# A change to a kernel

A Trainium2 kernel in raw Bass. Each change is traced through the code before it is run; then its result is given, and at the end why.

## The inputs

From the reference program:

~~~python
D_MODEL = 1024
BATCH = 1
SEQ = 512
DEPTH = 1
PLE_DIM = 256
D_MIX = D_MODEL
W_GRP = D_MIX // 4
N_HEADS_GRP = 4
HEAD_DIM = W_GRP // N_HEADS_GRP
GMLP_CHUNK = 128
RGLRU_CONV = 4
RGLRU_C = 8.0
HGRN_CHUNK = 64
POOL_WINDOWS = (2, 4, 8, 16)
D_FF = 2816
FFN_CONV = 3
EPS = 1e-6
COLS_A = 2 * W_GRP
COLS_B = 2 * W_GRP
COLS_C = 4 * W_GRP
COLS_D = W_GRP
OFF_B = COLS_A
OFF_C = OFF_B + COLS_B
OFF_D = OFF_C + COLS_C
D_PROJ = OFF_D + COLS_D
DEPTH_2 = 2
HEAD_DIM_2 = 64
ATTN_Q_HEADS = 8
ATTN_KV_HEADS = 2
ATTN_GROUP = ATTN_Q_HEADS // ATTN_KV_HEADS
ATTN_WIDTH = ATTN_Q_HEADS * HEAD_DIM_2
ATTN_KV_WIDTH = ATTN_KV_HEADS * HEAD_DIM_2
WINDOW = 128
ATTN_BLOCK = 128
RWKV_HEADS = 8
RWKV_WIDTH = RWKV_HEADS * HEAD_DIM_2
DECAY_LORA = 64
ICLR_LORA = 64
GATE_LORA = 128
RWKV_SIZES = (RWKV_WIDTH, RWKV_WIDTH, RWKV_WIDTH, DECAY_LORA, ICLR_LORA, GATE_LORA)
RWKV_COLS = sum(RWKV_SIZES)
RWKV_LN_EPS = 64e-5
RET_HEADS = 8
RET_WIDTH = RET_HEADS * HEAD_DIM_2
RET_CHUNK = 128
def setup_inputs(seed=0):
    out = dict(first_inputs(seed))
    for name, value in second_inputs(seed + 1).items():
        if name != "x":
            out[name + "_2"] = value
    return out
def setup_inputs(seed=0):
    import zlib
    import numpy as np
    out = dict(_drawn_inputs(seed))
    spreads = {}
    factors = {'a_ln_g': 8.0,
     'a_ln_b': 7.787,
     'b_ba': 8.0,
     'b_bx': 8.0,
     'c_norm_g': 5.286,
     'norm2_g': 2.71,
     'norm3_g': 26.327,
     'attn_q_norm_g_2': 8.0,
     'attn_k_norm_g_2': 8.0,
     'attn_sinks_2': 147.906,
     'rwkv_w2_2': 8.0,
     'rwkv_a0_2': 3.614,
     'rwkv_k_k_2': 7.183,
     'rwkv_k_a_2': 5.912,
     'rwkv_lnx_g_2': 6.065,
     'rwkv_lnx_b_2': 5.984,
     'norm2_g_2': 2.706}
    for name, (base, spread) in spreads.items():
        noise = np.random.default_rng([zlib.crc32(name.encode()), seed]).standard_normal(out[name].shape)
        drawn = base * np.exp(spread * noise) if base else spread * noise
        out[name] = jnp.asarray(drawn.astype(out[name].dtype))
    for name, factor in factors.items():
        out[name] = (out[name] * factor).astype(out[name].dtype)
    return out
~~~

## The kernel

This version passes the check below. Parts that the changes do not touch are left out, as marked.

~~~python
from contextlib import ExitStack
import numpy as np
import concourse.bass as bass
from concourse import mybir
F32, F32R, U32 = mybir.dt.float32, mybir.dt.float32r, mybir.dt.uint32
ACT, ALU = mybir.ActivationFunctionType, mybir.AluOpType
AX = mybir.AxisListType
P = 128
T = 512
NT = T // P
D = 1024
DC = D // P
# ... lines 13 to 20 left out
B1_IN, X_OUT, O_PAIRS, PE_PAIRS = 9, 4, 24, 8
FFN_PAIRS = sum(PARTS) + X_OUT * len(PARTS)
B1_PAIRS = B1_IN + 2 * X_OUT + FFN_PAIRS + PE_PAIRS
# ... lines 24 to 58 left out
    lev = [(i[:, None] // (2 * m) == i[None, :] // (2 * m)) & (i[:, None] % (2 * m) < m) & (i[None, :] % (2 * m) >= m)
           for m in (1, 2, 4, 8, 16, 32, 64)]
# ... lines 61 to 80 left out
def build(nc, dram, out):
    ctx = ExitStack()
    with ctx:
# ... lines 84 to 132 left out
        z_at, _ = place("z_at", (6, T), offset=rw_at + 2 * C4)
# ... lines 134 to 170 left out
        an = {}
        for name, shape in (("v", (2, P)), ("s", (2, 4, 2 * P)), ("pT", (8, 2, P)), ("o", (4, P)), ("mx", (8,)),
                            ("nm", (8,)), ("sum", (8,)), ("es", (8,))):
            an[name], _ = place("an_" + name, shape)
        at[0] = max(end_rt, at[0])
        an["k"], _ = place("an_k", (2, P + T))
        assert at[0] <= 229376, at[0]
        at[0] = mixer
        an["rs"], _ = place("an_rs", (4, T))
        an["sq"], _ = place("an_sq", (5, T))
        assert at[0] <= end_rt, at[0]
        acc = [ctx.enter_context(nc.psum_tensor(f"acc{s}", [P, T], F32)) for s in range(2)]
        bank = [ctx.enter_context(nc.psum_tensor(f"bank{s}", [P, T], F32)) for s in range(6)]
# ... lines 184 to 194 left out
        y_ready, x_in, squared = sem("y_ready"), [sem(f"x_in{c}") for c in range(DC)], sem("squared")
# ... lines 196 to 203 left out
        s2 = {n: sem("rw_" + n) for n in (
            "z", "lora_in", "wa", "sig", "kks", "L", "exp", "nrm_in", "nrm", "rn", "root", "kh", "ops", "tr", "tok",
            "sc", "scev", "g1", "tl", "y", "yi", "g", "xt", "gev", "w", "wev", "au", "auev", "tq", "tev", "qev", "dd", "y0", "st",
            "yo", "gd", "ysq", "yvar", "yroot", "gate", "done")}
        s3 = {n: sem("rt_" + n) for n in (
            "z", "sw", "vT", "rot", "sc", "st", "ktr", "kz", "vt", "o", "rev", "osb", "osum", "root", "silu", "done")}
        s4 = {n: sem("an_" + n) for n in (
            "sq", "ss", "root", "kn", "kc", "sc", "mx", "p", "pn", "pT", "pTe", "o", "done")}
# ... lines 212 to 225 left out
        def _(sp):
# ... lines 227 to 246 left out
            load(B1_IN - 2, ("w1_in", "w1_in"), I + 2, from_pair=2); I += B1_IN
# ... lines 248 to 253 left out
            load(PE_PAIRS, ("w1_pg", "w1_pe"), I); I += PE_PAIRS
            with sp.Fori(0, LAYERS) as l:
# ... lines 256 to 261 left out
                sp.wait_ge(s2["done"], l * NT + NT)
# ... lines 263 to 275 left out
        def _(pool):
# ... lines 277 to 301 left out
            split(B1_IN, (DC, DC), 0)
# ... lines 303 to 309 left out
            split_pair((4, 4), B1_IN)
# ... lines 311 to 317 left out
            split_pair((4, 4), B1_IN + 1)
# ... lines 319 to 333 left out
            split_pair((4, 4), B1_IN + 2)
# ... lines 335 to 352 left out
            split_pair((4, 4), B1_IN + 3)
            split(X_OUT, (4, 4), B1_IN + X_OUT)
            I = ffn_split(B1_IN + 2 * X_OUT)
            split(PE_PAIRS, (DC, 2), I)
# ... lines 357 to 390 left out
        def _(pe):
# ... lines 392 to 396 left out
            def slot(s, I, a, chunks, early=False):
                hi, lo = a
                if early:
                    pe.wait_ge(w_half[s], I + 1)
                else:
                    pe.wait_ge(w_split[s], I + 2)
                pe.wait_ge(acc_free[s], I + 1)
                pe.sem_inc(pe_turn, 1)
                n = len(chunks)
                for m, v in ((0, hi), (0, lo), (1, hi)):
                    w = (w_hi, w_lo)[m]
                    if early and m == 1:
                        pe.wait_ge(w_split[s], I + 2)
                        pe.sem_inc(pe_turn, 1)
                    for k, c in enumerate(chunks):
                        last = mm(acc[s][:], w[:, s, k * P:(k + 1) * P], v[:, c, :], v is hi and m == 0 and k == 0, m == 1 and k == n - 1)
                    if v is lo:
                        last.then_inc(hi_done[s], 1)
                last.then_inc(slot_done[s], 1)
# ... lines 416 to 429 left out
            def normed(pairs, I, count, stat):
                late(0, I, xg, full, xg_ready, count)
                stats(stat)
                slot(1, I, xg, full)
# ... lines 434 to 439 left out
            def hid_slots(I, n, count, ahead=0):
                if not ahead:
                    late(0, I, hid, range(n), hid_ready, count)
                    slot(1, I, hid, range(n))
# ... lines 444 to 462 left out
            def slots(pairs, I0, a, chunks):
                with pe.Fori(0, pairs) as i:
                    for s in range(2):
                        slot(s, I0 + i, a, chunks)
            xg, hid, yy, em = (xg_hi, xg_lo), (hid_hi, hid_lo), (y_hi, y_lo), (emb_hi, emb_lo)
            y1, y2, four = (y1_hi, y1_lo), (y2_hi, y2_lo), range(4)
# ... lines 469 to 487 left out
            slot(1, 0, xg, full)
            def pair(i):
                for s in range(2):
                    slot(s, i, xg, full)
# ... lines 492 to 521 left out
            pair(7)
            itok = z[:, 16:18, :].rearrange("p (s t) c -> p s (t c)", s=1)[:, 0, :].rearrange("p (n c) -> p n c", n=NT)
            count = 0
            for lev in range(8):
                pe.wait_ge(s1["qk"], lev + 1)
                for half in range(2):
                    if count >= 12:
                        pe.wait_ge(s1["sca"], count - 11)
                    elif count >= 2:
                        pe.wait_ge(s1["scev"], count - 1)
                    elif count == 0:
                        pe.wait_ge(s1["gel"], 1)
                    for tile in range(2):
                        for j in range(2):
                            for p in range(2):
                                sl = slice((2 * half + tile) * P, (2 * half + tile + 1) * P)
                                r = slice(p * HD, (p + 1) * HD)
                                kk, qq = (m1[("tc", "th")[lev % 2]], m1[("tb", "tg")[lev % 2]]) if lev < 7 else (m1["te"], z[:, 6:8, :])
                                last = mm(bank[2 * (count % 2) + p][:, (2 * tile + j) * P:(2 * tile + j + 1) * P],
                                          kk[r, j, sl], qq[r, j, sl], True, True)
                    last.then_inc(s1["sc"], 1)
                    count += 1
                if lev == 0:
                    pe.wait_ge(s1["z"], 7)
# ... lines 546 to 556 stand in the diff
                    for n in range(NT - 1):
                        for j in range(2):
# ... lines 559 to 564 stand in the diff
                        for j in range(2):
                            last = mm(bank[4 + n // 2][:, (2 * (n % 2) + j) * P:(2 * (n % 2) + j + 1) * P], states(n)[:, j * P:(j + 1) * P],
                                      itok[:, n, j * P:(j + 1) * P], True, True)
                    last.then_inc(s1["kv"], 1)
            pe.wait_ge(s1["st"], NT - 1)
            pe.wait_ge(s1["qe"], 1)
            for j in range(2):
                for n in range(1, NT):
                    sl = slice(n * P, (n + 1) * P)
                    mm(bank[4 + j][:, sl], states(n - 1)[:, j * P:(j + 1) * P], z[:, 14 + j, sl], n == 1, False, True)
            pe.wait_ge(s1["scev"], 12)
            pe.wait_ge(s1["sca"], 4)
            for j in range(2):
                for n in range(NT):
                    for p in range(2):
                        h = 2 * j + p
                        last = mm(bank[4 + j][p * HD:(p + 1) * HD, n * P:(n + 1) * P], itok[:, n, h * HD:(h + 1) * HD],
                                  att[:, n // 2, p, 2 * (n % 2) + j, :], False, True, True)
                last.then_inc(s1["os"], 1)
            pe.wait_ge(s1["pool"], 1)
            for j in range(2):
                last = mm(bank[2 + j][:], K["dw"][:, j, :], z[:, 12 + j, :], True, True)
            last.then_inc(s1["dwy"], 1)
            for j in range(2):
# ... lines 589 to 591 left out
            late(0, B1_IN + X_OUT, yy, rest, y_ready, 4, (2, 3, 0, 1))
            slot(1, B1_IN + X_OUT, yy, rest)
            slots(X_OUT - 1, B1_IN + X_OUT + 1, yy, rest)
            I = feed_forward(B1_IN + 2 * X_OUT, 0, DC, 2, 10)
            late(0, I, xg, full, xg_ready, 2 * DC)
            stats(3)
            slot(1, I, em, range(2))
            with pe.Fori(1, PE_PAIRS) as i:
                slot(0, I + i, xg, full, early=True)
                slot(1, I + i, em, range(2), early=True)
            stats(4)
            with pe.Fori(0, LAYERS) as l:
                I = B1_PAIRS + l * LAYER_PAIRS
                def after(name, j, k, per):
                    pe.wait_ge(s2[name], l * 4 * per + j * per + k)
                    pe.sem_inc(pe_turn, 1)
# ... lines 608 to 776 left out
                slot(1, I, xg, full)
                with pe.Fori(1, 3) as i:
                    for s in range(2):
                        slot(s, I + i, xg, full)
# ... lines 781 to 785 left out
                with pe.Fori(3, 6) as i:
                    for s in range(2):
                        slot(s, I + i, xg, full)
                for k in range(3, -1, -1):
                    sums(0, k)
                with pe.Fori(6, RW_PAIRS) as i:
                    for s in range(2):
                        slot(s, I + i, xg, full)
# ... lines 794 to 797 left out
                def query_sums(i):
                    pe.wait_ge(s4["sq"], AT_PAIRS * l + i + 1)
                    pe.sem_inc(pe_turn, 1)
                    for c in range(2 * i, 2 * i + 2):
                        last = head_sums(bank[c][:], an["sq"][:, c, :])
                    last.then_inc(s4["ss"], 1)
                def key_sums():
                    pe.wait_ge(s4["sq"], AT_PAIRS * l + AT_PAIRS)
                    pe.sem_inc(pe_turn, 1)
                    head_sums(bank[4][:], an["sq"][:, 4, :])
                    for n in range(NT):
                        last = nc.tensor.transpose(bank[5][:, n * P:(n + 1) * P], z_at[:, 5, n * P:(n + 1) * P], K["ident"][:])
                    last.then_inc(s4["ss"], 1)
                slot(0, I, xg, full)
                slot(1, I, xg, full)
                variance(3)
                slot(0, I + 1, xg, full)
                slot(1, I + 1, xg, full)
                query_sums(0)
                slot(0, I + 2, xg, full)
                after("done", 3, 1, 1)
                query_sums(1)
                slot(1, I + 2, xg, full)
                I = I + AT_PAIRS
                pe.wait_ge(s4["root"], AT_PAIRS * l + 1)
                pe.sem_inc(pe_turn, 1)
                pe.wait_ge(s2["done"], l * NT + NT)
# ... lines 825 to 828 left out
                def after(sems, name, n, k=1, per=1):
                    pe.wait_ge(sems[name], (l * NT + n) * per + k)
                    pe.sem_inc(pe_turn, 1)
# ... lines 832 to 835 left out
                def values(n):
                    if n == 0:
                        pe.wait_ge(s4["root"], AT_PAIRS * l + AT_PAIRS)
# ... lines 839 to 842 left out
                def attend(n):
                    after(s4, "kc", n)
                    for j in range(4):
                        for p in range(2):
                            r = slice(p * HD, (p + 1) * HD)
                            last = mm(bank[2 * p + j // 2][:, (j % 2) * 2 * P:(j % 2 + 1) * 2 * P], z_at[r, j, n * P:(n + 1) * P],
                                      an["k"][r, j // 2, n * P:(n + 2) * P], True, True)
                    last.then_inc(s4["sc"], 1)
                rotate(0)
                for n in range(NT):
# ... lines 853 to 858 left out
                    else:
                        slot(0, F, xg, full)
# ... lines 861 to 870 left out
                    slot(1, F, y1, four)
# ... lines 872 to 884 left out
                    slot(0, F + 1, xg, full)
                    after(s3, "osb", n)
                    head_sums(bank[4][:], rt["sq"][:].rearrange("p a b -> p (a b)")).then_inc(s3["osum"], 1)
                    if n < NT - 1:
                        rotate(n + 1)
                        values(n + 1)
                    else:
                        after(s3, "rev", NT)
                        attend(0)
                    slot(1, F + 1, y1, four)
                I = O + 2 * NT
                for n in range(NT):
                    F = I + 2 * n
                    slot(0, F, xg, full)
                    if n == 0:
                        pe.wait_ge(s3["done"], l * NT + NT)
                        pe.sem_inc(pe_turn, 1)
                    slot(1, F, y2, four)
                    slot(0, F + 1, xg, full)
                    for p in range(2):
                        after(s4, "pn", n, p + 1, 2)
                        for j in range(4):
                            for b in range(2):
                                last = nc.tensor.transpose(bank[2 * p + j // 2][:, (2 * (j % 2) + b) * P:(2 * (j % 2) + b + 1) * P],
                                                           an["s"][:, p, j, b * P:(b + 1) * P], K["ident"][:])
                        last.then_inc(s4["pT"], 1)
                    slot(1, F + 1, y2, four)
# ... lines 912 to 917 stand in the diff
                        for b in range(2):
                            last = mm(bank[4][p * HD:(p + 1) * HD, j * P:(j + 1) * P], an["v"][:, b, kv * HD:(kv + 1) * HD],
                                      an["pT"][:, 4 * p + j, b, :], b == 0, b == 1)
                    last.then_inc(s4["o"], 1)
                I = I + 2 * NT
                slot(0, I, xg, full)
                pe.wait_ge(s4["done"], l * NT + NT)
                pe.sem_inc(pe_turn, 1)
                slot(1, I, y1, four)
                with pe.Fori(1, DC) as j:
                    slot(0, I + j, xg, full)
                    slot(1, I + j, y1, four)
                I = I + DC
                hid0 = FFC + l * (DC + FFC)
                hid_slots(I, DC, hid0); I = I + X_OUT
                feed_forward(I, hid0 + DC, DC * (2 * l + 4), 2 * l + 6)
        @block.vector
        def _(dve):
            v = nc.vector
            for s in range(2):
                dve.sem_inc(acc_free[s], 1)
            def tt(o, a, b, op=ALU.mult):
                return v.tensor_tensor(o, a, b, op)
            def done(s, I):
# ... lines 942 to 953 left out
            def add_to_x(I0, rounds=None, final=False):
                def low_half(j):
                    dve.wait_ge(hi_ready, rounds + j + 1)
                    tt(sumsq[:], sumsq[:], bank[2 + j % 2][:], ALU.add)
                    tt(xg_lo[:, j, :], bank[j % 2][:], bits(xg_hi[:, j, :]), ALU.subtract).then_inc(xg_ready, 1)
                if rounds is not None:
                    v.memset(sumsq[:], 0.0)
                for j in range(DC):
                    done(j % 2, I0 + j // 2)
# ... lines 963 to 966 left out
                    if rounds is not None:
                        dve.sem_inc(x_ready, 1)
                        if j > 0:
                            low_half(j - 1)
                if rounds is not None:
                    dve.drain()
                    low_half(DC - 1)
            def scaled(s, I, dst):
                done(s, I)
# ... lines 976 to 1129 left out
            def decays(lev):
                m, e = 1 << lev, m1[("ta", "tf")[lev % 2]]
                for j in range(2):
                    lj = lf[:, j, :].rearrange("p (b m) -> p b m", m=2 * m)
                    tt(e[:, j, :].rearrange("p (b m) -> p b m", m=2 * m), lj, lj[:, :, m - 1:m].to_broadcast([P, T // (2 * m), 2 * m]), ALU.subtract)
                dve.drain()
                dve.sem_inc(s1["ex"], 1)
# ... lines 1137 to 1144 left out
            def chosen(lev):
                for half in range(2):
                    dve.wait_ge(s1["sc"], 2 * lev + half + 1)
                    for p in range(2):
                        v.copy_predicated(att[:, half, p], mid(K["hgmask"][:, lev, :], 4), r3(bank[2 * half + p][:], 4))
                    dve.drain()
                    dve.sem_inc(s1["scev"], 1)
            def added(tiles):
                if 0 in tiles:
                    dve.wait_ge(s1["kv"], 1)
                    ms(z[:, 8:10, :])
                    dve.drain()
                for n in tiles:
                    for j in range(2):
                        for p in range(2):
                            r, c = slice(p * HD, (p + 1) * HD), slice(j * P + p * HD, j * P + (p + 1) * HD)
                            new = bank[4 + n // 2][r, (n % 2) * 2 * P + c.start:(n % 2) * 2 * P + c.stop]
                            if n == 0:
                                v.tensor_copy(states(n)[r, c], new)
                            else:
                                v.scalar_tensor_tensor(states(n)[r, c], states(n - 1)[r, c], sml[r, 56 + 4 * j + n:57 + 4 * j + n], new,
                                                       ALU.mult, ALU.add)
                    dve.drain()
                    dve.sem_inc(s1["st"], 1)
            def partial(i):
                for s in range(2):
                    done(s, B1_IN + i)
                    tt(x[:, 2 * i + s, :], x[:, 2 * i + s, :], acc[s][:], ALU.add).then_inc(acc_free[s], 1)
            decays(0)
# ... lines 1174 to 1198 stand in the diff
                    added(range(1, NT - 1))
            dve.sem_inc(s1["qk"], 1)
            partial(3)
            dve.wait_ge(s1["sca"], 4)
            chosen(7)
            for j in range(2):
                dve.wait_ge(s1["os"], j + 1)
                v.tensor_copy(m1["tb"][:, j, :], bank[4 + j][:])
                dve.drain()
                tt(m1["ta"][:, j, :], m1["tb"][:, j, :], m1["tb"][:, j, :])
                dve.drain()
                dve.sem_inc(s1["osq"], 1)
            dve.wait_ge(s1["dwy"], 1)
            for j in range(2):
                v.tensor_scalar(m1["tg"][:, j, :], bank[2 + j][:], col(U_DS + j), None, ALU.mult)
            dve.drain()
            for j in range(2):
                splitted(y_hi[:, 6 + j, :], y_lo[:, 6 + j, :], m1["tg"][:, j, :]).then_inc(y_ready, 1)
            dve.wait_ge(s1["o"], 1)
            tt(m1["tb"][:], m1["tb"][:], m1["ta"][:])
            dve.drain()
            for j in range(2):
                v.scalar_tensor_tensor(m1["tb"][:, j, :], m1["tb"][:, j, :], col(U_CN + j), z[:, 10 + j, :], ALU.mult, ALU.mult)
            dve.drain()
            for j in range(2):
                splitted(y_hi[:, 4 + j, :], y_lo[:, 4 + j, :], m1["tb"][:, j, :]).then_inc(y_ready, 1)
            dve.drain()
            ms(ffn["pad"][:, :, 0:2])
            add_to_x(B1_IN + X_OUT, DC)
            norm_end(2)
            I, pre = B1_IN + 2 * X_OUT, 0
# ... lines 1230 to 1258 left out
            ms(sumsq[:])
            ms(sumsq_fin)
            dve.drain()
            def embedding_gate(j):
                scaled(0, I + j, ffn["t"][:]).then_inc(acc_free[0], 1)
                dve.drain()
                dve.sem_inc(h_pre, 1)
            def embedding(j):
                dve.wait_ge(h_act, FFC + j + 1)
                done(1, I + j)
                tt(bank[1][:], acc[1][:], ffn["act"][:]).then_inc(acc_free[1], 1)
                dve.drain()
                tt(x[:, j, :], x[:, j, :], bank[1][:], ALU.add)
                dve.drain()
                dve.sem_inc(x_ready, 1)
            def squares(j, count):
                dve.wait_ge(hi_ready, 3 * DC + count)
                tt(sumsq[:], sumsq[:], bank[2 + j % 2][:], ALU.add)
                tt(sumsq_fin, sumsq_fin, bank[4 - 4 * (j % 2)][:], ALU.add)
            def low_half(c, count):
                dve.wait_ge(hi_ready, 3 * DC + count)
                v.scalar_tensor_tensor(xg_lo[:, c, :], x[:, c, :], K["gains"][:, G_L, c:c + 1], bits(xg_hi[:, c, :]),
                                       ALU.mult, ALU.subtract).then_inc(xg_ready, 1)
            for j in range(PE_PAIRS):
# ... lines 1283 to 1292 stand in the diff
            for c in range(2, DC):
                low_half(c, DC + 1 + c)
            dve.wait_ge(root_ready, 4)
            v.tensor_copy(rstd_fin, rstd[:])
            tt(sumsq[:], sumsq_fin, rstd[:])
            dve.drain()
            tt(sumsq[:], sumsq[:], rstd[:])
            dve.drain()
            dve.sem_inc(sumsq_ready, 1)
            vec2 = K["vec2"]
            def pcol(k, n=4):
                return vec2[:, k:k + n]
            with dve.Fori(0, LAYERS) as l:
                I = B1_PAIRS + l * LAYER_PAIRS
                dve.wait_ge(layer_in, load_wait * (1 + len(RWKV)) * (l + 1))
                dve.wait_ge(root_ready, 2 * l + 5)
                tt(rstd[:], rstd[:], rstd_fin)
                dve.drain()
                v.tensor_scalar(rw["stay"][:], pcol(V_MU, 14), -1.0, 1.0, ALU.mult, ALU.add)
                v.scalar_tensor_tensor(rw["centre"][:], K["headones"][:], -1.0 / HD, K["ident"][:], ALU.mult, ALU.add)
                def shifted(i, s, j):
                    h, zj = bank[2 + s], z_rw[:, j, :]
                    scaled(s, I + i, h[:]).then_inc(acc_free[s], 1)
                    dve.drain()
# ... lines 1317 to 1320 left out
                def after(name, j, k, per):
                    dve.wait_ge(s2[name], l * 4 * per + j * per + k)
# ... lines 1323 to 1329 left out
                def decays(j, step):
                    zr, zk = z_rw[:, j, :], z_rw[:, 4 + j, :]
                    if step == 1:
                        after("sig", j, 1, 1)
                        dve.sem_inc(dve_turn, 1)
                        v.tensor_tensor_scan(Lr, K["reset64"][:], eM, 0.0, ALU.mult, ALU.add)
                        dve.drain()
                    elif step == 2:
                        tt(eM, Lr, eM, ALU.subtract)
                        v.tensor_scalar(rw["end"][:], in_chunks(Lr)[:, :, CH - 1], -DECAY, None, ALU.mult)
                        say("L")
                    elif step == 4:
                        after("sig", j, 1, 1)
                        dve.sem_inc(dve_turn, 1)
                        v.tensor_scalar(kp, ra, -1.0, pcol(V_KA + j, 1), ALU.add, ALU.mult)
                        dve.drain()
                    elif step == 5:
                        v.scalar_tensor_tensor(kp, kp, 1.0, zk, ALU.add, ALU.mult)
                        dve.drain()
                    elif step == 6:
                        v.scalar_tensor_tensor(bon, zr, pcol(V_RK + j, 1), kp, ALU.mult, ALU.mult)
                        say("nrm_in")
# ... lines 1352 to 1365 left out
                def low(j):
                    tt(y1_lo[:, j, :], z_rw[:, 4 + j, :], bits(y1_hi[:, j, :]), ALU.subtract)
                    say("done")
# ... lines 1369 to 1373 left out
                def rwkv_pair(j):
# ... lines 1375 to 1418 left out
                    for lev in range(1, 6):
# ... lines 1420 to 1430 left out
                        elif lev == 5:
                            take(0, 1)
                            if j < 3:
                                decays(j + 1, 1)
# ... lines 1435 to 1444 left out
                        elif lev == 4 and j < 3:
                            decays(j + 1, 4)
# ... lines 1447 to 1449 left out
                    if j < 3:
                        for step in (2, 5, 6):
                            decays(j + 1, step)
                    after("dd", j, 1, 7)
                    v.tensor_copy(rw["S"][:, 1, :], bank[2][:, 0:HD])
# ... lines 1455 to 1464 left out
                        v.scalar_tensor_tensor(rw["S"][:, i + 1, :], rw["S"][:, i, :], rw["pc"][:, n, c:c + 1],
                                               bank[2 + c][:, n * HD:(n + 1) * HD], ALU.mult, ALU.add)
# ... lines 1467 to 1473 left out
                for i in range(RW_PAIRS):
# ... lines 1475 to 1480 left out
                    if i == 3:
                        for step in range(1, 3):
                            decays(0, step)
                    if i == 4:
                        for step in range(4, 7):
                            decays(0, step)
# ... lines 1487 to 1490 left out
                ms(an["k"][:, :, 0:P])
                def normalise_queries(i):
                    dve.wait_ge(s4["root"], AT_PAIRS * l + i + 1)
                    for c in (2 * i, 2 * i + 1):
                        v.scalar_tensor_tensor(z_at[:, c, :], z_at[:, c, :], pcol(V_GQ, 1), an["rs"][:, c, :], ALU.mult, ALU.mult)
                for i in range(AT_PAIRS):
                    for s in range(2):
                        scaled(s, I + i, z_at[:, 2 * i + s, :]).then_inc(acc_free[s], 1)
# ... lines 1499 to 1503 left out
                    for c in (2 * i, 2 * i + 1):
                        if c < 5:
                            tt(an["sq"][:, c, :], z_at[:, c, :], z_at[:, c, :])
                    dve.drain()
                    dve.sem_inc(s4["sq"], 1)
# ... lines 1509 to 1515 left out
                def branch(i, first, dst):
                    dve.wait_ge(o_sig, l * O_PAIRS + i + 1)
                    done(1, first + i)
# ... lines 1519 to 1525 left out
                def after(sems, name, n, k=1, per=1):
                    dve.wait_ge(sems[name], (l * NT + n) * per + k)
# ... lines 1528 to 1546 left out
                for n in range(NT):
# ... lines 1548 to 1553 left out
                    dve.wait_ge(s4["root"], AT_PAIRS * l + AT_PAIRS)
                    for kv in (1, 0):
                        r, at_n = slice(kv * HD, (kv + 1) * HD), slice(n * P + P, n * P + 2 * P)
                        v.scalar_tensor_tensor(an["k"][r, kv, at_n], z_at[r, 4, n * P:(n + 1) * P], vec2[r, V_GK:V_GK + 1],
                                               an["k"][r, 0, at_n], ALU.mult, ALU.mult)
                    dve.drain()
                    dve.sem_inc(s4["kn"], 1)
# ... lines 1561 to 1582 left out
                    say(s3, "done")
                ms(an["v"][:])
                dve.drain()
                def attended(n):
                    after(s4, "o", n)
                    v.tensor_copy(an["o"][:], r3(bank[4][:], 4))
                    dve.drain()
                    splitted(tile_of(y1_hi, 0, 4, n), tile_of(y1_lo, 0, 4, n), an["o"][:])
                    say(s4, "done")
                for n in range(NT):
                    def add_branch(k):
                        j = 2 * n + k
                        branch(DC + j, O, ffn["sq"][:])
                        tt(mixed[:, j, :], mixed[:, j, :], ffn["sq"][:], ALU.add)
                        dve.drain()
                    mask = K["atmask"][:, n, :]
                    after(s4, "sc", n)
                    for p in range(2):
                        hs = slice(4 * p, 4 * p + 4)
                        for b in range(2):
                            v.scalar_tensor_tensor(an["s"][:, p, 2 * b:2 * b + 2, :], r3(bank[2 * p + b][:], 2), HD ** -0.5, mid(mask, 2),
                                                   ALU.mult, ALU.add)
                        dve.drain()
                        v.tensor_reduce(an["mx"][:, hs], an["s"][:, p], AX.X, ALU.max)
                        dve.drain()
                        tt(an["mx"][:, hs], an["mx"][:, hs], pcol(V_SINK + 4 * p, 4), ALU.max)
                        dve.drain()
                        v.tensor_scalar(an["nm"][:, hs], an["mx"][:, hs], -1.0, None, ALU.mult)
                        tt(an["es"][:, hs], pcol(V_SINK + 4 * p, 4), an["mx"][:, hs], ALU.subtract)
                        say(s4, "mx")
                        if n == 0 and p == 0:
# ... lines 1614 to 1623 stand in the diff
                        tt(an["sum"][:, hs], an["sum"][:, hs], an["es"][:, hs], ALU.add)
                        dve.drain()
                        v.reciprocal(an["sum"][:, hs], an["sum"][:, hs])
# ... lines 1627 to 1635 stand in the diff
                with dve.Fori(0, DC) as j:
                    gate(2 * DC + j, O)
                    branch(2 * DC + j, O, ffn["h"][:])
                    tt(ffn["h"][:], ffn["h"][:], mixed[:, j, :], ALU.add)
                    dve.drain()
                    splitted(hid_hi[:, j, :], hid_lo[:, j, :], ffn["h"][:]).then_inc(hid_ready, 1)
                I = I + O_PAIRS
                dve.drain()
                add_to_x(I, 5 * DC + 2 * DC * l); I = I + X_OUT
                norm_end(2 * l + 6)
                swiglu(I, FFC + PE_PAIRS + l * FFC, 6 * DC + 2 * DC * l)
                ms(rstd_fin, 1.0)
                dve.drain()
                dve.sem_inc(sumsq_ready, 1)
        @block.scalar
        def _(act):
            def fn(o, i, f, **kw):
                return nc.scalar.activation(o, i, f, **kw)
            def rsqrt(o, sums, n, eps=None):
                if eps is None:
                    fn(o, sums, ACT.Ln)
                else:
                    fn(o, sums, ACT.Ln, scale=1.0 / n, bias=K["eps"][:, eps:eps + 1])
                act.drain()
                return fn(o, o, ACT.Exp, scale=-0.5)
            LOG_EXP, EXP_TANH, SIGMOID, SILU, GELU, SQRT = (
                "natural_log_exp_and_others", "exp_and_others", "sigmoid_and_others", "silu_and_others",
                "gelu_apprx_tanh_and_others", "sqrt_and_others")
            def table(name):
                nc.scalar.preload_act_table_set(name)
            def roots(count, load=True):
                if load:
                    table(LOG_EXP)
                act.wait_ge(stat_ready, count)
                act.sem_inc(act_turn, 1)
                rsqrt(rstd[:], bank[5][:], D, 0).then_inc(root_ready, 1)
            def high_halves(added, gain):
                table(LOG_EXP)
# ... lines 1674 to 1680 left out
            def gates(n, pre0, f, name, src="t"):
                table(name)
# ... lines 1683 to 1686 left out
            table(LOG_EXP)
# ... lines 1688 to 1701 left out
            table(GELU)
            act.wait_ge(s1["z"], 2)
            fn(z[:, 4:6, :], z[:, 4:6, :], ACT.Gelu_apprx_tanh).then_inc(s1["act1"], 1)
            table(SIGMOID)
# ... lines 1706 to 1711 left out
            table(GELU)
# ... lines 1713 to 1718 left out
            table(EXP_TANH)
# ... lines 1720 to 1722 left out
            table(LOG_EXP)
# ... lines 1724 to 1731 left out
            table(SQRT)
            act.wait_ge(s1["hx"], 1)
            fn(m1["tb"][:], m1["tb"][:], ACT.Sqrt, scale=2.0).then_inc(s1["hl"], 1)
            table(SIGMOID)
            act.wait_ge(s1["lf"], 1)
            fn(m1["te"][:], z[:, 8:10, :], ACT.Sigmoid, scale=-1.0)
            table(LOG_EXP)
# ... lines 1739 to 1741 left out
            table(SILU)
            act.wait_ge(s1["z"], 6)
            fn(z[:, 6:8, :], z[:, 6:8, :], ACT.Silu)
            table(LOG_EXP)
            for lev in range(7):
# ... lines 1747 to 1751 left out
                if lev == 0:
                    act.wait_ge(s1["vT"], 2)
                    for b in range(2):
                        last = fn(z[:, 16 + b, :], bank[4 + b][:], ACT.Copy)
# ... lines 1756 to 1763 left out
                if lev == KH_LEV + 1:
                    act.wait_ge(s1["khT"], 1)
                    for n in range(NT - 1):
                        last = fn(states(n), bank[4 + n // 2][:, (n % 2) * 2 * P:(n % 2 + 1) * 2 * P], ACT.Copy)
                    last.then_inc(s1["khv"], 1)
            for lev in (5, 6):
# ... lines 1770 to 1772 left out
                for half in range(2):
                    act.wait_ge(s1["sc"], 2 * lev + half + 1)
                    for p in range(2):
                        for r in range(0, P, 2 * m):
                            last = fn(att[r:r + m, half, p, :, r + m:r + 2 * m], r3(bank[2 * half + p][r:r + m, :], 4)[:, :, r + m:r + 2 * m], ACT.Copy)
                    last.then_inc(s1["sca"], 1)
            table(SILU)
            act.wait_ge(s1["z"], 8)
            fn(z[:, 10:12, :], z[:, 10:12, :], ACT.Silu)
            table(LOG_EXP)
            for j in range(2):
                act.wait_ge(s1["on"], j + 1)
                fn(m1["ta"][:, j, :], bank[j][:], ACT.Ln, scale=1.0 / HD, bias=K["eps"][:, 0:1])
            act.drain()
            fn(m1["ta"][:], m1["ta"][:], ACT.Exp, scale=-0.5).then_inc(s1["o"], 1)
            high_halves(0, G_N2)
            roots(2, False)
            gates(FFC, 0, ACT.Gelu_apprx_tanh, GELU, "cv")
            high_halves(DC, G_N3)
            roots(3, False)
            table(SIGMOID)
            def finished(j):
                act.wait_ge(x_ready, 2 * DC + j + 1)
                fn(bank[2 + j % 2][:], x[:, j, :], ACT.Square)
                fn(bank[4 - 4 * (j % 2)][:], x[:, j, :], ACT.Square, scale=K["gains"][:, G_FIN, j:j + 1])
                fn(x[:, j, :], x[:, j, :], ACT.Identity, scale=K["gains"][:, G_FIN, j:j + 1]).then_inc(hi_ready, 1)
            def high_half(c):
                fn(xg_hi[:, c, :], x[:, c, :], ACT.Identity, scale=K["gains"][:, G_L, c:c + 1]).then_inc(hi_ready, 1)
            for j in range(PE_PAIRS):
                act.wait_ge(h_pre, FFC + j + 1)
# ... lines 1803 to 1809 stand in the diff
                high_half(c)
            finished(DC - 1)
            for c in range(2, DC - 1):
# ... lines 1813 to 1819 stand in the diff
                act.wait_ge(s2["z"], 2 * l + 1)
                act.sem_inc(act_turn, 1)
                fn(z_rw[0:HD, 12, :], z_rw[0:HD, 12, :], ACT.Tanh)
                fn(z_rw[:, 13, :], z_rw[:, 13, :], ACT.Sigmoid).then_inc(s2["lora_in"], 1)
                vec2 = K["vec2"]
                def after(name, j, k, per):
                    act.wait_ge(s2[name], l * 4 * per + j * per + k)
                    act.sem_inc(act_turn, 1)
                def vcol(k):
                    return vec2[:, k:k + 1]
                def sigmoids(j):
                    after("wa", j, 1, 1)
                    fn(rw["eM"][:], bank[0][:], ACT.Sigmoid, bias=vcol(V_W0 + j))
                    fn(rw["a"][:], bank[5][:], ACT.Sigmoid, bias=vcol(V_A0 + j)).then_inc(s2["sig"], 1)
                def keys(j):
                    fn(rw["kk"][:], z_rw[:, 4 + j, :], ACT.Identity, scale=vcol(V_KK + j))
                    fn(rw["sq"][:], z_rw[:, 4 + j, :], ACT.Square, scale=vcol(V_KK + j)).then_inc(s2["kks"], 1)
                def exponentials(j):
                    after("L", j, 1, 1)
                    fn(rw["AR"][:, :, 0, :], r3(rw["eM"][:], NT), ACT.Exp, scale=-DECAY)
                    act.drain()
                    fn(rw["eM"][:], rw["Lr"][:], ACT.Exp, scale=DECAY)
                def to_end(j):
                    for i in range(8):
                        at = slice(i * CH, (i + 1) * CH)
                        fn(rw["Dl"][:, at], rw["Lr"][:, at], ACT.Exp, scale=DECAY, bias=rw["end"][:, i:i + 1])
                def swapped(p, src):
                    G = rw["G"][:, p].rearrange("p n t -> p (n t)")
                    if p == 0:
                        last = fn(G, src, ACT.Copy)
                    else:
                        for c in range(2):
                            last = fn(G[(1 - c) * HD:(2 - c) * HD, :], src[c * HD:(c + 1) * HD, :], ACT.Copy)
                    last.then_inc(s2["gev"], 1)
                def read_out(j):
                    after("yo", j, 1, 1)
                    y = z_rw[:, 4 + j, :].rearrange("p (n c t) -> p n c t", n=NT, c=2)
                    for c in range(2):
                        fn(y[:, :, c, :], r3(bank[4 + c][:, 0:T // 2], NT), ACT.Copy)
# ... lines 1859 to 1863 left out
                def rwkv_pair(j):
# ... lines 1865 to 1872 left out
                    fn(rw["tokV"][:].rearrange("p n e -> p (n e)"), bank[0][:], ACT.Copy)
                    fn(rw["tokK"][:].rearrange("p n e -> p (n e)"), bank[5][:], ACT.Copy).then_inc(s2["tok"], 1)
                    after("tr", j, 2, 2)
                    fn(rw["AW"][:, :, 0, 0, :], r3(bank[2][:], NT)[:, :, 0:HD], ACT.Copy)
                    for c in range(2):
                        fn(rw["AW"][(1 - c) * HD:(2 - c) * HD, :, 1, 0, :], r3(bank[2][c * HD:(c + 1) * HD, :], NT)[:, :, HD:P], ACT.Copy)
                    for p in range(2):
                        last = fn(rw["SCB"][:, p, :, 2, :], r3(bank[1][:], NT)[:, :, p * HD:(p + 1) * HD], ACT.Copy)
# ... lines 1881 to 1883 left out
                    if j < 3:
                        table(SIGMOID)
                    for lev in range(1, 6):
# ... lines 1887 to 1894 left out
                        if lev == 2:
                            after("w", j, 1, 1)
                            for p in range(2):
                                last = fn(rw["AW"][:, :, p, 1, :], r3(bank[(5, 0)[p]][:, 0:T // 2], NT), ACT.Copy)
                            last.then_inc(s2["wev"], 1)
                        elif lev == 3 and j < 3:
                            table(LOG_EXP)
                    after("au", j, 1, 1)
                    fn(rw["AU"][:, 0].rearrange("p n s t -> p (n s t)"), bank[0][:], ACT.Copy).then_inc(s2["auev"], 1)
                    after("tq", j, 1, 1)
                    for c in range(2):
                        last = fn(rw["T"][:, :, c, :], r3(bank[c][:], NT)[:, :, HD:P], ACT.Copy)
# ... lines 1907 to 1915 left out
                table(LOG_EXP)
# ... lines 1917 to 1926 left out
                def root_of(count, pairs):
                    act.wait_ge(s4["ss"], AT_PAIRS * l + count)
# ... lines 1929 to 1935 left out
                for i in range(2):
                    root_of(i + 1, [(an["rs"][:, c, :], c) for c in (2 * i, 2 * i + 1)]).then_inc(s4["root"], 1)
                root_of(3, [(an["k"][:, 0, P:], 4)])
                fn(z_at[:, 5, :], bank[5][:], ACT.Copy).then_inc(s4["root"], 1)
                table(SILU)
                act.wait_ge(s3["z"], l + 1)
                act.sem_inc(act_turn, 1)
                def after(sems, name, n, k=1, per=1):
                    act.wait_ge(sems[name], (l * NT + n) * per + k)
                    act.sem_inc(act_turn, 1)
                for n in range(NT):
                    after(s3, "vT", n)
                    fn(rt["vt"][:], bank[5][:], ACT.Copy).then_inc(s3["vt"], 1)
                    if n > 0:
                        after(s3, "done", n - 1)
                    fn(rt["gs"][:], tile_of(z_rt, 8, 4, n), ACT.Silu).then_inc(s3["silu"], 1)
                    table(SIGMOID)
                    gate_sigmoid(2 * n)
                    table(LOG_EXP)
                    after(s3, "osum", n)
                    rsqrt(rt["sq"][:], r3(bank[4][:], 4), HD, 0).then_inc(s3["root"], 1)
                    table(SIGMOID)
                    after(s4, "kn", n)
                    for kv in range(2):
                        r, q, at_n = slice(kv * HD, (kv + 1) * HD), slice((1 - kv) * HD, (2 - kv) * HD), slice(n * P + P, n * P + 2 * P)
                        last = fn(an["k"][q, kv, at_n], an["k"][r, kv, at_n], ACT.Copy)
                    last.then_inc(s4["kc"], 1)
                    gate_sigmoid(2 * n + 1)
                    table(SILU)
                table(EXP_TANH)
                act.drain()
                for n in range(NT):
                    for p in range(2):
                        after(s4, "mx", n, p + 1, 2)
                        fn(an["es"][:, 4 * p:4 * p + 4], an["es"][:, 4 * p:4 * p + 4], ACT.Exp)
                        for h in range(4 * p, 4 * p + 4):
                            s1h = an["s"][:, p, h % 4, :]
# ... lines 1973 to 1978 stand in the diff
                        after(s4, "pT", n, p + 1, 2)
                        for b in (2 * p, 2 * p + 1):
                            last = fn(an["pT"][:, 2 * b:2 * b + 2].rearrange("p a b c -> p (a b c)"), bank[b][:], ACT.Copy)
                    last.then_inc(s4["pTe"], 1)
                    gate_sigmoid(DC + 2 * n + 1)
                    table(EXP_TANH)
                table(SIGMOID)
                with act.Fori(0, DC) as i:
                    gate_sigmoid(2 * DC + i)
                high_halves(3 * DC + 2 * DC * l, G_L + 1 + 2 * l)
                roots(2 * l + 6, False)
                gates(FFC, FFC + PE_PAIRS + l * FFC, ACT.Silu, SILU)
                high_halves(4 * DC + 2 * DC * l, G_L + 2 + 2 * l)
def slots(w, order=None):
    k, n = w.shape[0] // P, w.shape[1] // P
    s = w.reshape(k, P, n, P).transpose(2, 1, 0, 3)
    if order is not None:
        s = s[np.asarray(order)]
    return np.ascontiguousarray(s).reshape(-1, 2, P, k * P)
def columns(v):
    return np.ascontiguousarray(v.reshape(-1, P).T)
def per_head(v):
    return np.concatenate([v, v]).reshape(P, 1)
# ... lines 2002 to 2020 left out
    both = [c for j in range(FFC) for c in (j, FFC + j)]
# ... lines 2022 to 2084 left out
~~~

## The check

Each version is built for the chip and then run in the instruction-level simulator with its race detector on. The run must end, and the outputs must be finite and agree with the reference within bounds. A version can fail by a data race, a semaphore race, a deadlock, NaN or inf, wrong values, a read of memory that it has not written, or a refusal by the build. The simulator fills memory that was never written with NaN and refuses most reads of bytes that still belong to an earlier tile.

## Change 1, to the kernel above

~~~diff
--- before.py
+++ after.py
@@ -546,11 +546,6 @@
                     pe.wait_ge(s1["sig"], 1)
                     transposed(4, m1["th"])
                     pair(8)
-                if 2 <= lev < 6:
-                    if lev == 2:
-                        pe.wait_ge(y_ready, 4)
-                    for s in range(2):
-                        slot(s, B1_IN + lev - 2, yy, four)
                 if lev == KH_LEV:
                     pe.wait_ge(s1["kh"], 1)
                     pe.wait_ge(s1["iev"], 1)
@@ -559,6 +554,11 @@
                             o = bank[4 + n // 2][:, (2 * (n % 2) + j) * P:(2 * (n % 2) + j + 1) * P]
                             last = nc.tensor.transpose(o, z[:, 8 + j, n * P:(n + 1) * P], K["ident"][:])
                     last.then_inc(s1["khT"], 1)
+                if 2 <= lev < 6:
+                    if lev == 2:
+                        pe.wait_ge(y_ready, 4)
+                    for s in range(2):
+                        slot(s, B1_IN + lev - 2, yy, four)
                 if lev == KV_LEV:
                     pe.wait_ge(s1["khv"], 1)
                     for n in range(NT - 1):
@@ -912,6 +912,8 @@
                     after(s4, "pTe", n)
                     if n < NT - 1:
                         attend(n + 1)
+                    if n > 0:
+                        after(s4, "done", n - 1)
                     for h in range(8):
                         j, p = h // 2, h % 2
                         kv = h // 4
@@ -1174,25 +1176,24 @@
             take(6, m1["th"])
             decays(1)
             for lev in range(7):
-                if 0 < lev < 6:
-                    decays(lev + 1)
                 dve.wait_ge(s1["hl"], lev + 2)
                 if lev == 1:
                     dve.wait_ge(s1["vT"], 2)
                 decayed(lev)
                 dve.sem_inc(s1["qk"], 1)
-                if 0 < lev < 6:
-                    chosen(lev - 1)
-                if lev > 3:
-                    partial(lev - 4)
                 if lev == 0:
                     for j in range(2):
                         splitted(y_hi[:, j, :], y_lo[:, j, :], m1["tg"][:, j, :])
                     dve.drain()
                     dve.sem_inc(y_ready, 4)
                     take(7, z[:, 10:12, :])
-                if lev == 1:
+                if lev == 2:
                     take(8, z[:, 12:14, :])
+                if 0 < lev < 6:
+                    chosen(lev - 1)
+                    decays(lev + 1)
+                if 2 < lev < 6:
+                    partial(lev - 3)
                 if lev == KV_LEV + 1:
                     added(range(1))
                 if lev == KV_LEV + 2:
@@ -1283,10 +1284,9 @@
                 embedding_gate(j)
                 if j > 0:
                     squares(j - 1, j)
-                if j == PE_PAIRS - 1:
-                    low_half(0, DC)
                 embedding(j)
-            low_half(1, DC + 1)
+            for c in range(2):
+                low_half(c, DC + c)
             squares(DC - 1, DC + 2)
             dve.drain()
             dve.sem_inc(sumsq_ready, 1)
@@ -1614,10 +1614,6 @@
                             gate(DC, O)
                     if n > 0:
                         gate(DC + 2 * n, O)
-                        after(s4, "o", n - 1)
-                    v.tensor_copy(an["v"][:, 0, :], an["v"][:, 1, :])
-                    dve.drain()
-                    v.tensor_copy(an["v"][:, 1, :], z_at[:, 5, n * P:(n + 1) * P])
                     for p in range(2):
                         hs = slice(4 * p, 4 * p + 4)
                         after(s4, "p", n, p + 1, 2)
@@ -1627,9 +1623,9 @@
                         dve.drain()
                         tt(an["s"][:, p], an["s"][:, p], bc(an["sum"][:, hs], 2 * P))
                         say(s4, "pn")
+                    add_branch(0)
                     if n > 0:
                         attended(n - 1)
-                    add_branch(0)
                     gate(DC + 2 * n + 1, O)
                     add_branch(1)
                 attended(NT - 1)
@@ -1803,7 +1799,6 @@
                 fn(ffn["act"][:], ffn["t"][:], ACT.Sigmoid).then_inc(h_act, 1)
                 if j < PE_PAIRS - 1:
                     finished(j)
-            table(LOG_EXP)
             act.drain()
             act.wait_ge(slot_done[0], B1_PAIRS + 1)
             for c in range(2):
@@ -1813,7 +1808,7 @@
                 high_half(c)
             act.drain()
             high_half(DC - 1)
-            roots(4, False)
+            roots(4)
             with act.Fori(0, LAYERS) as l:
                 roots(2 * l + 5)
                 table(SIGMOID)
@@ -1973,6 +1968,12 @@
                             fn(s1h, s1h, ACT.Exp, bias=an["nm"][:, h:h + 1], accum_out=an["sum"][:, h:h + 1])
                         act.drain()
                         act.sem_inc(s4["p"], 1)
+                        if p == 0:
+                            if n > 0:
+                                after(s4, "o", n - 1)
+                            fn(an["v"][:, 0, :], an["v"][:, 1, :], ACT.Copy)
+                            act.drain()
+                            fn(an["v"][:, 1, :], z_at[:, 5, n * P:(n + 1) * P], ACT.Copy)
                     table(SIGMOID)
                     gate_sigmoid(DC + 2 * n)
                     for p in range(2):
~~~

### Trace

**Step 1. The hunks.**
- PE level loop: the four `yy` slot pairs of levels 2 to 5 move behind the `KH_LEV` transposes (acc[0], acc[1], banks 4 and 5, `kh`, `iev`, `khT`).
- PE attention loop: new `after(s4, "done", n - 1)` ahead of the bank[4] matmuls.
- DVE level loop: `decays(lev + 1)` moves behind `chosen(lev - 1)`; `take(8)` moves from level 1 to 2; `partial(lev - 3)` at levels 3 to 5 replaces `partial(lev - 4)` at levels 4 to 6.
- DVE embedding: `low_half(0, DC)` moves out of the loop.
- DVE attention: the `o` wait, both `an["v"]` copies and a drain leave; `add_branch(0)` precedes `attended(n - 1)`.
- ACT: `table(LOG_EXP)` is dropped, `roots(4)` loads it instead.
- ACT attention: after p == 0, an `o` wait and the two `an["v"]` copies.

**Step 2. Does moving `decays` starve `hl`?** DVE waits `hl` at lev + 2. `decays(0)` and `decays(1)` run before the loop. Iteration 1 makes decays(2), iteration 5 makes decays(6). Iteration lev + 1 needs decays(lev + 1), issued in iteration lev. Between them stands `chosen(lev - 1)`, which needs `sc` up to 2·lev. For lev = 1 that is sc 2: PE counts 0 and 1, which need qk 1 and `gel`. For lev = 3, sc 6: counts 4 and 5 need scev 3 and 4, from chosen(1) in iteration 2. For lev = 5, sc 10: counts 8 and 9 need scev 7 and 8, from chosen(3) in iteration 4. No cycle in the printed waits.

**Step 3. Are the exponent buffers overwritten early?** decays(lev + 1) writes ta or tf by parity, last used at lev - 1. `decayed(lev - 1)` is earlier on DVE, and its `hl` wait covers the ACT side. The tb/tc and tg/th operands of lev - 2 are released because chosen(lev - 2), in iteration lev - 1, waited for their `sc`. That happens before decayed(lev), as needed.

**Step 4. `take(8)` and acc.** PE issues `pair(8)` at level 0; its acc_free threshold is 9, met after take(7) at DVE level 0. take(8) at DVE level 2 brings acc_free to 10, the threshold of slot B1_IN = 9 at PE level 2. PE counts 4 and 5 need scev 3 and 4, which DVE gives after take(8), and take(8) needs only pair(8). This closes. The later reader of z[12:14] waits on counted progress through `pool`; the Pool lines are omitted.

**Step 5. `partial`.** Level 3: partial(0) waits for pair 9, issued by PE at level 2. PE level 3 uses pair 10, needing acc_free 11 from partial(0). DVE reaches partial(0) after chosen(2), which needs PE level 2 scores, before pair 9. Level 4: partial(1), pair 10 from PE level 3. Level 5: partial(2), pair 11 from PE level 4. partial(3) stays after the loop: pair 12 from PE level 5. All four indices occur once and in order. `added(range(1))` at KV_LEV + 1 needs `kv` of PE level KV_LEV, and the partial just before it needs slots of that same PE level.

**Step 6. KH transposes ahead of slots.** They write banks 4 and 5, guarded by `iev` for the ACT reads of those banks and `kh` for z[8:10]. The slots write only acc, so there is no bank overlap. ACT's `khT` wait is met sooner. Could `kh` depend on one of the slots now behind it? Its producer and the values of KH_LEV and KV_LEV are in omitted lines. If Pool made `kh` behind a split that needs those slots, a cycle would exist; no printed line shows that. PE at KV_LEV still waits `khv`, from ACT level KH_LEV + 1, which needs decays(KH_LEV + 1) and the `khT` of PE's KH_LEV transposes.

**Step 7. `qk` now precedes `decays`.** Printed PE use of `qk` is reading tb/tc/tg/th, te and z[:, 6:8], none of which decays writes. For att, chosen(4) in half 0 gives scev 9 before PE count 10, hence before sc 11 and ACT's level 5 copies. That order holds.

**Step 8. Embedding counts.** ACT increments hi_ready seven times in `finished(0..6)`, then high_half(0) is +8, high_half(1) +9, finished(7) +10, c = 2 to 6 give +11 to +15, high_half(7) +16. DVE waits low_half(0) at DC = 8, low_half(1) at 9, squares(7) at 10, low_half(c) at 9 + c: 11 to 16. Exact. finished(7) needs x_ready from embedding(7), which no longer sits behind low_half(0). xg_lo overwrites follow ACT's slot_done[0] wait through hi_ready.

**Step 9. Table.** high_half uses Identity and finished uses Square, the latter already run under SIGMOID inside the loop. The Trainium skill's ScalarE page says cheap functions such as copy and identity are in every set, and the back end puts a load before an activation that needs one. `roots(4)` loads LOG_EXP before Ln and Exp.

**Step 10. `an["v"]` on ACT.** For n = 0, DVE's memset and drain precede `mx`, for which ACT waits; v0 takes zeros and v1 takes z_at[5]. z_at[5] was written by ACT, and `act.drain()` stands before the loop. The read of v1 and its overwrite are split by `act.drain()`. For n = 1, ACT waits `o` at 1, so PE's reads of v are finished; n = 3 waits 3. PE's next read follows `pTe`, attached to a later ACT instruction, and the p = 1 drain also lies between. The operands are SBUF and legal for ScalarE. The pT copies also follow the `o` wait, replacing the route through DVE.

**Step 11. Can that wait hang?** ACT at n needs o(n - 1). PE's o(n - 1) needs pTe(n - 1), attend(n), and done(n - 2). DVE gives done(n - 2) in iteration n - 1, before gate and add_branch(1). DVE cannot produce mx(n) without that iteration having ended, and none of those actions needs ACT at n. For n = 1 no done is required. Closed.

**Step 12. bank[4] reuse.** DVE reads bank[4] in attended(n - 1), now after add_branch(0), which frees acc[1]. So slot(1, F + 1) no longer implies the read ended. The new PE wait is l·NT + n; `say(s4, "done")` fires once per tile, and attended(n - 1) makes exactly that value. attended(n - 1) waits o(n - 1), earlier on PE; add_branch(0) waits gate_sigmoid(DC + 2n) and slot(1, F), both ahead of PE's wait. Thus ordered and live at n = 1 and n = 3. n = 0 has no done wait, its bank[4] predecessor being covered by `mx` and `pn` from DVE.

**Step 13. The removed DVE drain.** What follows reads `an["sum"]` after the `p` wait; the es and sum bytes come across that semaphore. Nothing needed the drain apart from the copies that left.

**Step 14. Weighing.** No fault follows from printed lines. The riskiest new accesses are bank[4], closed by `after(s4, "done", n - 1)`, and `an["v"]`, closed by `after(s4, "o", n - 1)` with `pTe`. The residue is a hang through the omitted producer of `kh` or Pool's split order. The forecast is a pass.

Verdict before the run: it passes the check (chance of passing: 84 in 100).

### Result

The version passed the check. It also gave the right result on a Trainium2 chip.

## Why change 1 passed

A near version failed with a data race:

~~~text
PsumBankConflict: PSUM bank conflict (core 0): PE WRITE(bank4) and the earlier DVE READ(bank4) both use PSUM bank 6, partitions 0-31, and nothing orders them: the earlier instruction is DVE instruction #1036 and engine PE is only synchronized with DVE instructions through #1034.
Prior Instruction I-11240 : DVE TensorCopy wait:S[an_o]>=R[DVE_tmp_9863] out=[dt.float32@an_o_163_set:[[512, 128], [1, 512]]] in=[dt.float32@bank4_set:[[512, 128], [1, 512]]] 
[cut]
~~~

From that version to this one:

~~~diff
--- before.py
+++ after.py
@@ -913,4 +913,6 @@
                     if n < NT - 1:
                         attend(n + 1)
+                    if n > 0:
+                        after(s4, "done", n - 1)
                     for h in range(8):
                         j, p = h // 2, h % 2
~~~

The weakest place is bank[4] in the attention loop. DVE's `attended(n - 1)` reads it with `v.tensor_copy(an["o"][:], r3(bank[4][:], 4))`, while PE's matmuls for tile n overwrite it.

Before the change, `attended(n - 1)` stood ahead of `add_branch(0)`, so PE's `slot(1, F + 1, y2, four)` for tile n, which needs the acc[1] that `branch` frees, came after the read. The change puts `add_branch(0)` first. The free of acc[1] then no longer says that bank[4] has been read, and `pn` and `pTe` are also satisfied without it.

The new PE line `after(s4, "done", n - 1)` waits for l·NT + n, the increment that `say(s4, "done")` gives after the copy of tile n - 1.

The near version lacks only those two lines. Its message names PE WRITE(bank4) against the DVE TensorCopy from bank4 into an_o, with PE synchronized only through DVE #1034 while the copy is #1036. That is the pair the wait orders. The rule is both the message's and the PSUM page's: two engines must not touch one bank and quadrant unordered, and the chip does not arbitrate.

The trace in hindsight. Step 12 decided it: it found that `slot(1, F + 1)` "no longer implies the read ended" and closed it with the new wait, recounted as l·NT + n. The near version's run confirms that step.

Step 8's count holds: it gives `low_half(c)` at "9 + c: 11 to 16", and DC + 1 + c for c = 2 to 7 is indeed 11 to 16.

Steps 4 and 6 rested on left-out Pool lines, and step 6 left the producer of `kh` open; the pass shows no cycle there. The slot split order is settled likewise.

To carry over. When a DVE block that frees an accumulator is moved ahead of a PSUM read, check whether PE's wait on that accumulator was also what ordered its next write to the read bank, and which wait now does.
